# A change to a kernel

A Trainium2 kernel in raw Bass. Each change is traced through the code before it is run; then its result is given, and at the end why.

## The inputs

From the reference program:

~~~python
D_MODEL = 1024
BATCH = 1
SEQ = 512
DEPTH = 2
DEC_BATCH = 8
DEC_SEQ = 4
PAST_LEN = 4096
PAGE_SIZE = 128
D_MIX = D_MODEL
GROUP_WIDTH = D_MIX // 4
HEAD_DIM = 64
CONV_WIDTH = 4
EPS = 1e-6
SSD_WIDTH = GROUP_WIDTH
SSD_HEADS = SSD_WIDTH // HEAD_DIM
SSD_STATE = 64
SSD_GROUPS = 2
SSD_CONV_DIM = SSD_WIDTH + 2 * SSD_GROUPS * SSD_STATE
SSD_CHUNK = 64
RET_WIDTH = GROUP_WIDTH
RET_HEADS = RET_WIDTH // HEAD_DIM
RET_CHUNK = 64
ROPE_BASE = 10000.0
GLA_WIDTH = GROUP_WIDTH
GLA_HEADS = 4
GLA_KEY_WIDTH = GLA_WIDTH // 2
GLA_DK = GLA_KEY_WIDTH // GLA_HEADS
GLA_DV = GLA_WIDTH // GLA_HEADS
GLA_GATE_RANK = 16
GLA_GATE_TEMP = 16.0
GLA_CHUNK = 16
LRU_WIDTH = GROUP_WIDTH
LRU_BLOCKS = LRU_WIDTH // HEAD_DIM
LRU_BLOCK_DIM = HEAD_DIM
LRU_C = 8.0
D_FF = -(-8 * D_MODEL // (3 * 256)) * 256
IN_DIM = sum(IN_WIDTHS)
kernel_name = 'hybrid_parallel_heads_decode_step'
~~~

The reference program's inputs, by name, type and shape:

~~~text
x_prompt: float32 [1, 512, 1024]
x_sample: float32 [8, 4, 1024]
state_ssd_conv: float32 [2, 8, 3, 512]
state_ssd: float32 [2, 8, 4, 64, 64]
state_ret: float32 [2, 8, 4, 64, 64]
state_gla: float32 [2, 8, 4, 32, 64]
state_lru_conv: float32 [2, 8, 3, 256]
state_lru: float32 [2, 8, 256]
norm_mix: float32 [2, 1024]
w_in: float32 [2, 1024, 3092]
ssd_conv_w: float32 [2, 4, 512]
ssd_conv_b: float32 [2, 512]
ssd_dt_bias: float32 [2, 4]
ssd_a_log: float32 [2, 4]
ssd_d: float32 [2, 4]
ssd_norm: float32 [2, 256]
ret_norm: float32 [2, 256]
gla_w_gate2: float32 [2, 16, 128]
gla_b_gate: float32 [2, 128]
gla_norm: float32 [2, 256]
lru_conv_w: float32 [2, 4, 256]
lru_conv_b: float32 [2, 256]
lru_w_a: float32 [2, 4, 64, 64]
lru_b_a: float32 [2, 256]
lru_w_x: float32 [2, 4, 64, 64]
lru_b_x: float32 [2, 256]
lru_lambda: float32 [2, 256]
w_out: float32 [2, 1024, 1024]
norm_ffn: float32 [2, 1024]
w_gate: float32 [2, 1024, 2816]
w_up: float32 [2, 1024, 2816]
w_down: float32 [2, 2816, 1024]
norm_final: float32 [1024]
~~~

## The kernel

This version passes the check below. Parts that the changes do not touch are left out, as marked.

~~~python
from contextlib import ExitStack
import numpy as np
import concourse.bass as bass
from concourse import mybir
ALU = mybir.AluOpType
ACT = mybir.ActivationFunctionType
F32 = mybir.dt.float32
F32R = mybir.dt.float32r
P = 128
DM = 1024
KT = DM // P
DEPTH = 2
SEQ = 512
NSEQ = 8
SLEN = 4
NS = NSEQ * SLEN
TOK = SEQ + NS
HALF = TOK // 2
PITCH = 320
PAST = 4096
EPS = 1e-6
DFF = 2816
FT = DFF // P
CH = [(c, c * P, P) for c in range(SEQ // P)] + [(4, SEQ, NS)]
SAMPLE = 4
# ... lines 26 to 73 left out
STEPS = [(layer, *name) for layer in range(DEPTH) for name in ORDER]
# ... lines 75 to 83 left out
def low_by(j):
    layer, kind, i = STEPS[j]
    if kind == "unit":
        if (layer, i) in ((0, 0), (0, 1)):
# ... lines 88 to 93 left out
        if by == FROM_HBM else LOW_BY[:j + 1].count(by) for j, by in enumerate(LOW_BY)]
NEGATED = [LOW_BY[:j + 1].count(FROM_HBM) for j in range(len(STEPS))]
# ... lines 96 to 102 stand in the diff
    at, out = 0, {}
    for name, w in widths:
        out[name] = (at, w)
        at += w
    return out, at
# ... lines 108 to 118 stand in the diff
    ("lru_conv_b", 2), ("ssd_d", 2), ("ssd_norm", 2), ("ret_norm", 2), ("gla_norm", 2), ("gla_b", 1),
    ("lru_b_a", 2), ("lru_b_x", 2), ("lru_lambda", 2), ("dt_bias", 5), ("a_log", 5), ("lru_h0", 16),
    ("history", 6 * NSEQ * 3), ("lru_w", 512), ("gate2", P)])
GATES_AT = PARAM["lru_w"][0]
SLOTS = {}
def at_slot(s, name, *args):
    SLOTS.setdefault(s, []).append((name, *args))
# ... lines 126 to 129 left out
for _c in range(5):
# ... lines 131 to 136 left out
    at_slot(36 + 2 * _c + _late, "ret_b", _c)
at_slot(21, "gla_pre", 0)
at_slot(23, "lru_gates")
# ... lines 140 to 148 stand in the diff
    at_slot(_s, "rotate", _i)
# ... lines 150 to 165 stand in the diff
    def at(self, layer, n):
        return layer * self.per_layer + (self.start + n)
def trunk(nc, weights, params, consts, x, s_ssd, s_ret, s_gla, y, o_conv, o_ssd, o_ret, o_gla, o_lru,
          n_ssd, n_ret, n_gla):
    with ExitStack() as ctx:
        def sb(name, cols, dt=F32, parts=P):
            return ctx.enter_context(nc.sbuf_tensor(name, [parts, *cols], dt))
        def sem(name):
            return ctx.enter_context(nc.semaphore(name))
        def signal(name, per_layer, start=0):
            return Signal(sem(name), per_layer, start)
# ... lines 177 to 183 stand in the diff
        pr, pg = sb("pr", [DEPTH, GATES_AT]), sb("pg", [NPARAM - GATES_AT])
        rs_bcast = sb("rs_bcast", [TOK])
        sp_x, sp_a, sp_e, sp_z = (sb(n, [19]) for n in ("sp_x", "sp_a", "sp_e", "sp_z"))
# ... lines 187 to 191 left out
        rstd = sb("rstd", [20])
        ones, zero = sb("ones", [1]), sb("zero", [1])
        sq_sum = sb("sq_sum", [TOK])
        PT = sq_sum[:, 0:4 * P].rearrange("p (h i) -> p h i", h=4)
        early = ExitStack()
        p1 = early.enter_context(nc.sbuf_tensor("p1", [P, HALF], F32))
        early.close()
# ... lines 199 to 205 stand in the diff
        sxh, sxl = sxh_rows[:, :, :, 0:HALF], sxl_rows[:, :, :, 0:HALF]
        wsum = early.enter_context(nc.sbuf_tensor("wsum", [P, 4 * BLOCK], F32))
        up = early.enter_context(nc.sbuf_tensor("up", [P, TOK], F32))
# ... lines 209 to 217 stand in the diff
        S0 = sb("S0", [1024])
        S1 = Vx[:, 0:1024]
        sq = Vx[:, 1024:1024 + 2 * TOK].rearrange("p (t n) -> p t n", t=2)
# ... lines 221 to 224 left out
        ret_gate = gqkc[:, 0:2, :]
        gv = sb("gv", [2, TOK])
        rq, rk, rv = sb("rq", [2, TOK]), sb("rk", [2, TOK]), sb("rv", [2, TOK])
        early = ExitStack()
# ... lines 229 to 231 left out
        tz = sb("tz", [2, TOK])
# ... lines 233 to 235 left out
        early = ExitStack()
        xbc = early.enter_context(nc.sbuf_tensor("xbc", [P, 4, TOK], F32))
# ... lines 238 to 240 left out
        early = ExitStack()
# ... lines 242 to 252 left out
        dense, M = bank[0:3], bank[3:8]
        bank_a, bank_b, bank_c = M[0:2], M[2:4], M[4]
        first, second = slice(0, HALF), slice(HALF, TOK)
        def cst(name, parts=P, lo=0, n=None):
            at, w = CONST[name]
            return cs[0:parts, at + lo:at + (w if n is None else lo + n)]
        def exact(name, parts=P, lo=0, n=None):
            at, w = EXACT[name]
            return cx[0:parts, at + lo:at + (w if n is None else lo + n)]
        def par(layer, name, i=0, n=1):
# ... lines 263 to 312 left out
        gla_diff, gla_exp, gla_pre, gla_a, gla_bin, gla_b, gla_s, gla_o = (
# ... lines 314 to 316 left out
        ret_a, ret_bin, ret_b, ret_s = (signal(n, 5) for n in ("ret_a", "ret_bin", "ret_b", "ret_s"))
        gate_in = signal("gate_in", 8)
        gate_act = signal("gate_act", 8)
        y_out = signal("y_out", 8)
# ... lines 321 to 328 stand in the diff
            signal(n, 1) for n in ("cent_mm", "cent_first", "cent_second", "cent_out"))
        x_rounded, exact_done = sem("x_rounded"), sem("exact_done")
# ... lines 331 to 347 left out
        def weight_cols(j):
            layer, kind, i = STEPS[j]
# ... lines 350 to 354 left out
        def halves(row):
            return row.rearrange("p (t n) -> p t n", t=2)
# ... lines 357 to 360 left out
        def _(sp):
# ... lines 362 to 370 left out
            sp.dma_start(S1[:, 0:NEXACT], consts[:, NCONST + KT:NCONST + KT + NEXACT]).then_inc(exact_loaded, 16)
            sp.wait_ge(lo_vector, 1)
            load(3)
            sp.dma_start(cs[:, 0:LATE], consts[:, 0:LATE]).then_inc(consts_loaded, 16)
            for n in range(4, ALL):
# ... lines 376 to 388 left out
                if n == 9:
                    sp.dma_start(cs[:, LATE:], consts[:, LATE:NCONST]).then_inc(late_consts_loaded, 16)
# ... lines 391 to 396 left out
            sp.wait_ge(stored, DEPTH * STORES)
        @block.gpsimd
# ... lines 399 to 404 stand in the diff
                    nc.gpsimd.dma_start(wl[:, place(j)], weights[n][:, lo:lo + width],
                                        accum_op=ALU.add).then_inc(lo_added[BLOCK0[j] % RING], 16)
                elif LOW_BY[j] == ON_POOL:
                    whole = raw_cols(layer * NUNIT + i) if kind == "unit" else sum_cols(kind)
                    pool.wait_ge(hi_done, j + 1)
                    nc.gpsimd.tensor_tensor(wl[:, place(j)], whole, wh[:, place(j)].bitcast(F32),
                                            ALU.subtract).then_inc(lo_pool, 1)
        @block.scalar
        def _(act):
# ... lines 414 to 417 left out
            def hi_block(j, negated_before=False):
                layer, kind, i = STEPS[j]
                if kind in SUM_PLACE:
                    act.wait_ge(sum_made.sem, sum_made.at(layer, 3 * i + SUM_MADE[kind]))
                    whole = sum_cols(kind)
                else:
                    n, lo, width = weight_cols(j)
                    act.wait_ge(raw_loaded[RAW_SLOT[n]], RAW_LOADS[n])
                    whole = raw_cols(n, lo, width)
                if LOW_BY[j] == FROM_HBM and not negated_before:
                    a(wl[:, place(j)], whole, ACT.Copy, scale=-1.0).then_inc(negated, 1)
                a(wh[:, place(j)], whole, ACT.Copy).then_inc(hi_done, 1)
            def negate_after(j, ahead):
                act.wait_ge(product_done, PRODUCTS[j])
                n, lo, width = weight_cols(ahead)
                act.wait_ge(raw_loaded[RAW_SLOT[n]], RAW_LOADS[n])
                a(wl[:, place(ahead)], raw_cols(n, lo, width), ACT.Copy, scale=-1.0).then_inc(negated, 1)
            def hi_after(j, negated_before=False):
                layer, kind, i = STEPS[j]
# ... lines 437 to 490 left out
            for layer in range(DEPTH):
# ... lines 492 to 504 left out
                def ssd_a_(c):
                    act.wait_ge(ssd_a.sem, ssd_a.at(layer, c + 1))
                    if c == SAMPLE:
                        a(st_e[:, 0:2 * NSEQ + 1], M[1][:, 0:2 * NSEQ + 1], ACT.Exp)
                        a(st_e[:, 2 * NSEQ + 1:], M[1][:, 2 * NSEQ + 1:2 * NSEQ + 2], ACT.Exp,
                          scale=-1.0).then_inc(ssd_e.sem, 1)
# ... lines 511 to 528 left out
                def lru_gates(_=None):
# ... lines 530 to 540 left out
                    for t in range(2):
                        a(lru_u[t][:, 0:CW], lru_m[t][:, 0:CW], ACT.Tanh, scale=lru_pos[:, t:t + 1]).then_inc(lru_sig.sem, 1)
                def lru_scan(t):
                    act.wait_ge(lru_prod.sem, lru_prod.at(layer, t + 1))
                    a(lru_m[t][:, 0:CW], lru_m[t][:, 0:CW], ACT.Sqrt).then_inc(lru_root.sem, 1)
                def gla_gate(_=None):
# ... lines 547 to 554 left out
                    a(tz[:, 1, :], tz[:, 1, :], ACT.Ln, bias=1.0).then_inc(gla_ge.sem, 1)
                def gla_pre_(c):
# ... lines 557 to 565 left out
                    a(ge[:, 0:2, 0:n], ge[:, 0:2, 0:n], ACT.Exp, scale=s).then_inc(gla_exp.sem, 1)
                def gla_b_(c):
                    _, off, n = CH[c]
                    act.wait_ge(gla_b.sem, gla_b.at(layer, c + 1))
                    for t in range(2):
                        ins = a(gv[:, t, off:off + n], M[2 - t if c < SAMPLE else 2 + t][:, 0:n], ACT.Copy)
                    ins.then_inc(gla_o.sem, 1)
                def gate(i, func):
# ... lines 574 to 582 stand in the diff
                    act.wait_ge(y_out.sem, y_out.at(layer, i + 1))
                    a(gh[g][:, t, :], src, ACT.Copy).then_inc(y_hi.sem, 1)
                def gla_squares(_=None):
                    act.drain()
                    squares(gv[:])
                def ssd_squares(_=None):
                    act.wait_ge(n_in.sem, n_in.at(layer, 1))
# ... lines 590 to 597 stand in the diff
                    act.wait_ge(cent_first.sem, cent_first.at(layer, 1))
                    a(sq[:, 0, 0:SEQ], M[0][:], ACT.Square)
                    act.wait_ge(cent_out.sem, cent_out.at(layer, 1))
                    a(sq[:, :, SEQ:TOK], rv[:, :, SEQ:TOK], ACT.Square).then_inc(n_sq.sem, 1)
                def rotate_send(i):
                    act.wait_ge(rot_in.sem, rot_in.at(layer, 2 * i + 2))
                    for q in range(4):
                        to, of = slice(32 * q, 32 * q + 32), slice(32 * (q ^ 1), 32 * (q ^ 1) + 32)
                        act.dma_start((tz if i else rv)[to], (rq if i else rk)[of]).then_inc(rot_sent.sem, 16)
# ... lines 607 to 618 stand in the diff
                    if s % 2:
                        name = IN_UNITS[u][0]
# ... lines 621 to 655 left out
                def take_p1(p):
                    act.wait_ge(product_done, PRODUCTS[step(layer, "P1", p)])
                    act.wait_ge(c_taken.sem, c_taken.at(layer, p))
                    a(p1[:], bank_a[p % 2][:, 0:HALF], ACT.Copy).then_inc(p1_taken.sem, 1)
# ... lines 660 to 723 left out
        def _(dve):
            v = nc.vector
            tt, ts, stt, copy = v.tensor_tensor, v.tensor_scalar, v.scalar_tensor_tensor, v.tensor_copy
            def rms_mean(layer, i):
# ... lines 728 to 730 left out
                ts(rstd[0:NS, 4:5], stat[0:NS, 4:5], 1.0 / DM, EPS, ALU.mult, ALU.add).then_inc(mean_done.sem, 1)
            def rms_inverse(layer, i):
                dve.wait_ge(root_done.sem, root_done.at(layer, i + 1))
                v.reciprocal(rstd[:, 0:5], rstd[:, 0:5]).then_inc(rstd_done.sem, 1)
# ... lines 735 to 744 left out
            def add_squares(m):
                if 0 < m < KT - 1:
                    dve.drain()
                    tt(sq_sum[:], sq_sum[:], sq[:, m % 2, :], ALU.add).then_inc(sq_added.sem, 1)
            def xl_tile(layer, i, m, gain):
# ... lines 750 to 752 left out
                stt(xl[:, m], halves(h[:, m, :]), gain, xh[:, m].bitcast(F32), ALU.mult,
                    ALU.subtract).then_inc(xl_done.sem, 1)
                add_squares(m)
            v.memset(sp_x[:], 0.0).then_inc(dense_free.sem, 3)
            v.memset(rstd[:], 1.0)
# ... lines 758 to 763 stand in the diff
            for m in range(KT):
                dve.wait_ge(x_rounded, m + 1)
                stt(xl[:, m], halves(h[:, m, :]), tz[:, 0, m:m + 1], xh[:, m].bitcast(F32), ALU.mult,
                    ALU.subtract).then_inc(xl_done.sem, 1)
            dve.wait_ge(hi_done, 2)
            tt(wl[:, place(1)], raw_cols(1), wh[:, place(1)].bitcast(F32), ALU.subtract).then_inc(lo_vector, 1)
# ... lines 770 to 773 left out
            copy(cx[:], S1[:, 0:NEXACT]).then_inc(exact_done, 1)
            rms_rstd(0, -1)
            for layer in range(DEPTH):
# ... lines 777 to 780 left out
                def conv(t, half):
# ... lines 782 to 784 left out
                    if half == 0:
# ... lines 786 to 789 left out
                        tt(row[:, 3:3 + HALF], acc, rs_bcast[:, cols], ALU.mult).then_inc(dense_free.sem, 1)
# ... lines 791 to 844 left out
                def heads(ap):
                    return ap.rearrange("p (h d) -> p h d", h=4)
                def per_head(ap4, n, d):
                    return ap4.unsqueeze(2).to_broadcast([n, 4, d])
                def dt(_=None):
                    dve.wait_ge(dt_turned.sem, dt_turned.at(layer, 1))
                    dve.wait_ge(consts_loaded, 16)
                    bias = par(layer, "dt_bias", 0, 4)
# ... lines 853 to 882 left out
                def ssd_cum(_=None):
                    dve.wait_ge(cum_mm.sem, cum_mm.at(layer, 1))
                    copy(cum_rows[:], M[4][:])
                    dve.drain()
                    for rows in (slice(32, 64), slice(96, P)):
# ... lines 888 to 894 stand in the diff
                    ts(stacked(st_kl, 4), per_head(cst("gla_heads"), P, NS), st_log_a[:], None, ALU.mult)
                    ts(stacked(st_a, 2), cst("st_group").unsqueeze(2).to_broadcast([P, 2, 64]), st_log_a[:], None, ALU.mult)
                def ssd_a_sample():
                    dve.wait_ge(ssd_a.sem, ssd_a.at(layer, SAMPLE + 1))
                    ts(st_v, M[0][:, 160:224], sp_y[:, 16:17], None, ALU.mult)
                    copy(K[:, 0:P], M[0][:, 32:160])
                    dve.wait_ge(ssd_e.sem, ssd_e.at(layer, SAMPLE + 1))
# ... lines 902 to 905 left out
                    dve.wait_ge(ssd_dx.sem, ssd_dx.at(layer, SAMPLE + 1))
# ... lines 907 to 929 left out
                def ssd_b_(c):
# ... lines 931 to 939 left out
                    else:
                        if c == 0:
                            copy(S_ssd[:], M[2][:, 0:P])
                        else:
                            for r in range(2):
                                head = slice(64 * r, 64 * r + 64)
                                stt(S_ssd[:, head], S_ssd[:, head], E[:, r, P - 1:P], M[2][:, head], ALU.mult, ALU.add)
                    dve.drain().then_inc(ssd_s.sem, 1)
                def lru_scan(t):
# ... lines 949 to 971 left out
                def gla_pre_(c):
# ... lines 973 to 999 left out
                    dve.drain().then_inc(gla_pre.sem, 1)
                def gla_a_(c):
                    _, off, n = CH[c]
                    dve.wait_ge(gla_a.sem, gla_a.at(layer, c + 1))
# ... lines 1004 to 1031 left out
                def rotate(i):
# ... lines 1033 to 1036 left out
                    tt(swapped, swapped, cst("sin"), ALU.mult)
                    tt(buf, buf, cst("cos"), ALU.mult)
                    dve.drain()
# ... lines 1040 to 1046 stand in the diff
                def ret_a_(c):
                    _, off, n = CH[c]
                    if c < SAMPLE:
# ... lines 1050 to 1068 left out
                def ret_b_(c):
                    _, off, n = CH[c]
                    dve.wait_ge(ret_b.sem, ret_b.at(layer, c + 1))
# ... lines 1072 to 1088 left out
                def z_gate(t):
                    dve.wait_ge(gate_act.sem, gate_act.at(layer, t + 1))
# ... lines 1091 to 1103 stand in the diff
                    dve.wait_ge(y_hi.sem, y_hi.at(layer, i + 1))
                    tt(gl[g][:, t, :], src, gh[g][:, t, :].bitcast(F32), ALU.subtract).then_inc(y_lo.sem, 1)
                prompt, sample = slice(0, SEQ), slice(SEQ, TOK)
                def gla_norm_(i):
# ... lines 1108 to 1113 left out
                    ins.then_inc(n_used.sem, 1)
                def ssd_norm_(i):
                    dve.wait_ge(n_spread.sem, n_spread.at(layer, 4 + i))
                    for t in range(2):
                        ins = normed(xbc[:, t, :], sample if i else prompt, par(layer, "ssd_norm", t),
                                     M[4][:, 0:NS] if i else M[4][:])
# ... lines 1120 to 1127 stand in the diff
                    low(4 + t, G_GLA, t, tz[:, t, :])
                def lru_out(t):
                    dve.wait_ge(gate_act.sem, gate_act.at(layer, 3 + t))
# ... lines 1131 to 1137 stand in the diff
                    copy(rv[:, :, sample], M[2][:, 0:2 * NS].rearrange("p (t n) -> p t n", t=2))
                    dve.drain().then_inc(cent_out.sem, 1)
                    dve.wait_ge(cent_second.sem, cent_second.at(layer, 1))
                    copy(rv[:, 1, prompt], M[1][:])
                def ret_norm_(_=None):
                    dve.wait_ge(n_spread.sem, n_spread.at(layer, 6))
                    for t in range(2):
                        normed(rv[:, t, :], prompt, par(layer, "ret_norm", t), M[t][:])
                        ins = normed(rv[:, t, :], sample, par(layer, "ret_norm", t), M[2][:, t * NS:(t + 1) * NS])
# ... lines 1147 to 1161 stand in the diff
                    evacuate(s // 2, s % 2)
                    for name, *args in SLOTS.get(s, []):
# ... lines 1164 to 1172 left out
                def weight_sums(p):
# ... lines 1174 to 1177 left out
                    tt(wsum[:, 0:2 * BLOCK], raw_cols(n + 1), raw_cols(n, BLOCK), ALU.subtract).then_inc(sum_made.sem, 1)
                def second_sum(p):
                    dve.drain()
                    tt(sum_cols("P6"), sum_cols("P7"), raw_cols(layer * NUNIT + gate_unit(p), BLOCK, BLOCK),
                       ALU.add).then_inc(sum_made.sem, 1)
                def last_sum(p):
                    dve.drain()
                    tt(sum_cols("P4"), raw_cols(layer * NUNIT + gate_unit(p), 0, BLOCK), sum_cols("P6"),
                       ALU.subtract).then_inc(sum_made.sem, 1)
                def sum_low(kind, p):
                    j = step(layer, kind, p)
                    dve.wait_ge(hi_done, j + 1)
                    tt(wl[:, place(j)], sum_cols(kind), wh[:, place(j)].bitcast(F32), ALU.subtract).then_inc(lo_vector, 1)
                def part_low(m):
                    dve.wait_ge(x_part.sem, x_part.at(layer, m + 1))
                    parts = slice(0, 1) if m % 2 == 0 else slice(0, 2)
                    stt(xl[:, m, parts], halves(h[:, m, :])[:, parts], par(layer, "norm_ffn", m), xh[:, m, parts].bitcast(F32), ALU.mult,
                        ALU.subtract).then_inc(x_ready.sem, 1)
                def x_sums(k):
# ... lines 1197 to 1200 left out
                    tt(x_sum[:, 3, :], x_sum[:, 0, :], u2[:, 0, :], ALU.subtract).then_inc(x_summed.sem, 1)
                    stt(x_sum[:, 1, :], h[:, even, second], neg_gain[:, even:even + 1], u2[:, 0, :], ALU.mult, ALU.add)
                    dve.drain()
                    stt(x_sum[:, 2, :], h[:, odd, first], par(layer, "norm_ffn", odd), x_sum[:, 3, :], ALU.mult,
                        ALU.subtract).then_inc(x_summed.sem, 1)
# ... lines 1206 to 1322 left out
        def _(pe):
            mm = nc.tensor.matmul
            def turn(out, src, n_in=P):
                return nc.tensor.transpose(out, src, exact("ident", n_in, 0, n_in).bitcast(F32))
            def spread(out, c):
                n = CH[c][2]
                return turn(out, rstd[0:n, c:c + 1].to_broadcast([n, P]), n)
# ... lines 1330 to 1347 left out
            for layer in range(DEPTH):
# ... lines 1349 to 1436 left out
                def ssd_cum(_=None):
                    pe.wait_ge(dt_ready.sem, dt_ready.at(layer, 1))
                    for c in range(SAMPLE):
                        for q in range(4):
                            ins = mm(M[4][32 * q:32 * q + 32, c * P:(c + 1) * P], log_a[:, c, :],
                                     exact("upper" if q < 2 else "minus").bitcast(F32), start=True, stop=True,
                                     tile_position=(0, 32 * q))
                    ins.then_inc(cum_mm.sem, 1)
                def own_values(src, order):
                    for d, (e, t) in enumerate(order):
                        rows = slice(64 * e, 64 * e + 64)
                        ins = mm(M[0][32 * d:32 * d + 32, 160:224], src[rows, t, SEQ:TOK],
                                 exact("ident")[rows, rows].bitcast(F32), start=True, stop=True,
                                 tile_position=(64 * e, 32 * d))
                    return ins
                def sample_outputs(outs):
                    for d, out in enumerate(outs):
                        rows = slice(32 * d, 32 * d + 32)
                        mm(out, st_v[rows], st_p[rows], start=True, stop=False,
                           tile_position=(32 * d, out.base_partition()))
                    for d, out in enumerate(outs):
                        rows = slice(32 * d, 32 * d + 32)
                        mm(out, st_o[rows], exact("ident")[rows, rows].bitcast(F32), start=False, stop=True,
                           tile_position=(32 * d, out.base_partition()))
# ... lines 1461 to 1477 left out
                def ssd_b_sample():
                    pe.wait_ge(ssd_bin.sem, ssd_bin.at(layer, SAMPLE + 1))
                    sample_outputs([M[g][64 * r:64 * r + 64, 0:NS] for r in range(2) for g in range(2)])
                    for r in range(2):
                        rows = slice(64 * r, 64 * r + 64)
                        ins = mm(M[2 + r][:], K[rows, 0:P], st_vx[rows], start=True, stop=True)
                    ins.then_inc(ssd_b.sem, 1)
                def ssd_a_(c):
# ... lines 1486 to 1505 left out
                    for g in range(2):
                        rows = slice(64 * g, 64 * g + 64)
# ... lines 1508 to 1513 left out
                def ssd_b_(c):
# ... lines 1515 to 1521 left out
                    for hd in range(4 if c else 0):
                        g, r = hd // 2, hd % 2
                        rows = slice(64 * g, 64 * g + 64)
# ... lines 1525 to 1552 left out
                def gla_a_(c):
# ... lines 1554 to 1567 left out
                    for d in range(4):
                        for hd in range(4):
                            j, rows = (hd + d) % 4, slice(32 * hd, 32 * hd + 32)
# ... lines 1571 to 1575 left out
                def gla_b_(c):
# ... lines 1577 to 1589 left out
                    for hd in range(4 if c else 0):
                        t, e = hd // 2, hd % 2
                        rows = slice(32 * hd, 32 * hd + 32)
# ... lines 1593 to 1598 left out
                def ret_a_(c):
# ... lines 1600 to 1606 left out
                    if c == SAMPLE:
# ... lines 1608 to 1615 left out
                        own_values(rv, ((0, 0), (1, 0), (0, 1), (1, 1))).then_inc(ret_a.sem, 1)
# ... lines 1617 to 1621 left out
                    for t in range(2):
                        for e in range(2):
                            rows = slice(64 * e, 64 * e + 64)
# ... lines 1625 to 1627 left out
                def ret_b_(c):
                    pe.wait_ge(ret_bin.sem, ret_bin.at(layer, c + 1))
                    if c == SAMPLE:
                        sample_outputs([M[2 + t][64 * e:64 * e + 64, 0:NS] for t in range(2) for e in range(2)])
                        for t in range(2):
                            rows = slice(64 * t, 64 * t + 64)
                            ins = mm(M[t][:], K[rows, 0:P], st_vx[rows], start=True, stop=True)
                        ins.then_inc(ret_b.sem, 1)
# ... lines 1636 to 1641 left out
                    for hd in range(4 if c else 0):
                        t, e = hd // 2, hd % 2
                        rows = slice(64 * e, 64 * e + 64)
                        mm(M[3][64 * e:64 * e + 64, t * P:(t + 1) * P], S_ret[rows, 64 * t:64 * t + 64],
                           qt[rows, c % 2, t, :], start=False, stop=True, skip_group_check=True)
                    for hd in range(4):
                        t, e = hd // 2, hd % 2
# ... lines 1649 to 1699 stand in the diff
                    for t in range(2):
                        mm(M[t][:], cst("centre"), rv[:, t, 0:SEQ], start=True, stop=True)
                        ins = mm(M[2][:, t * NS:(t + 1) * NS], cst("centre"), rv[:, t, SEQ:TOK], start=True, stop=True)
                    ins.then_inc(cent_mm.sem, 1)
# ... lines 1704 to 1712 stand in the diff
                    "gla_a": gla_a_, "gla_b": gla_b_, "ret_a": ret_a_, "ret_b": ret_b_,
                    "gla_stat": lambda: head_stat(0), "gla_norm": gla_norm_, "ssd_stat": ssd_stat,
# ... lines 1715 to 1803 left out
            spread_rstd(DEPTH, -1)
def cut(a):
# ... lines 1806 to 1812 stand in the diff
        at += 0 if name in CONST else NCONST
        out[:a.shape[0], at:at + w] = a.reshape(a.shape[0], -1)
    p, q = np.arange(P)[:, None], np.arange(P)[None, :]
    masked = -2.0 ** 100
    put("ident", p == q)
    put("upper", p <= q)
# ... lines 1819 to 1824 stand in the diff
    log_gamma = np.log(1.0 - 2.0 ** (-5.0 - np.arange(4)))
    scale = 64 ** -0.5
    lg = log_gamma[None, :, None]
    put("ret_decay", np.where(p[:, None] <= q[None], scale * np.exp(lg * (q[None] - p[:, None])), 0.0))
    head = 2 * np.arange(2)[None, :] + p // 64
# ... lines 1830 to 1845 left out
    own_log_gamma = log_gamma[p // NS]
    put("st_ret_decay", np.where(st_keep, scale * np.exp(own_log_gamma * (i - row)), 0.0))
# ... lines 1848 to 1854 stand in the diff
    put("cos", np.tile(np.cos(ang), (4, 1)))
    put("sin", np.tile(np.concatenate([-np.sin(ang), np.sin(ang)]), (2, 1)))
# ... lines 1857 to 1862 left out
        for u, (_, c) in enumerate(IN_UNITS):
# ... lines 1864 to 1884 left out
        def put(name, a):
            at, w = PARAM[name]
            out[d, :a.shape[0], at:at + w] = a.reshape(a.shape[0], -1)
# ... lines 1888 to 1911 left out
def kernel(**inputs):
# ... lines 1913 to 1931 left out
    args = {k: nc.dram_tensor(k, v.shape, F32, kind="ExternalInput").ap() for k, v in arrays.items()}
    args |= {k: nc.dram_tensor(k, shape, F32, kind="ExternalOutput").ap() for k, shape in outs.items()}
# ... lines 1934 to 1951 left out
    return tuple(np.ascontiguousarray(o) for o in out)
~~~

## The check

Each version is built for the chip and then run in the instruction-level simulator with its race detector on. The run must end, and the outputs must be finite and agree with the reference within bounds. A version can fail by a data race, a semaphore race, a deadlock, NaN or inf, wrong values, a read of memory that it has not written, or a refusal by the build. The simulator fills memory that was never written with NaN and refuses most reads of bytes that still belong to an earlier tile.

## Change 1, to the kernel above

~~~diff
--- before.py
+++ after.py
@@ -96,7 +96,7 @@
 SUM_PLACE = {"P5": 0, "P7": 1, "P6": 2, "P4": 3}
 SUM_MADE = {"P5": 1, "P7": 1, "P6": 2, "P4": 3}
 GATE_ORDER, UP_ORDER = [1, 3, 5, 7, 0, 2, 4, 6], [0, 2, 4, 6, 1, 3, 5, 7]
-OUT_K = [0, 1, 6, 7, 4, 5, 2, 3]
+OUT_K = [6, 0, 1, 7, 4, 5, 2, 3]
 G_SSD, G_RET, G_GLA, G_LRU = 0, 1, 2, 3
 GLA_BANKS = (0, 2, 3, 4)
 def columns(widths):
@@ -108,11 +108,12 @@
 CONST, NCONST = columns([
     ("keep", P),
     ("reset_s", NS), ("ret_k", 4),
-    ("ret_last", 2), ("ret_last_s", 2), ("gla_heads", 4), ("pair", 2),
+    ("ret_last", 2), ("ret_last_s", 2), ("gla_heads", 4), ("pair", 34),
     ("st_seq", NSEQ), ("st_keep", NS), ("st_neg", NS), ("st_minus", P), ("st_after", P),
     ("st_group", 2), ("st_last", 2 * NSEQ), ("st_ret_decay", NS), ("st_ret_q", NSEQ), ("st_ret_k", 1),
     ("centre", P), ("ret_decay", 512), ("ret_q", 256), ("cos", TOK), ("sin", TOK)])
 LATE = CONST["centre"][0]
+NSPREAD = 4 * P
 EXACT, NEXACT = columns([("ident", P), ("upper", P), ("minus", P), ("neg", P), ("cum_head", 4), ("neg_cum_head", 4)])
 PARAM, NPARAM = columns([
     ("norm_ffn", 8), ("norm_next", 8), ("ssd_conv_w", 16), ("ssd_conv_b", 4), ("lru_conv_w", 8),
@@ -140,9 +141,8 @@
 for _i in range(2):
     at_slot(25 + 4 * _i, "rotate_send", _i)
     at_slot(36 + 2 * _i, "z_gate", _i)
-    at_slot(40 + _i, "ssd_norm", _i)
+    at_slot(42 + _i, "ssd_norm", _i)
     at_slot(44 + 2 * _i, "gla_out", _i)
-    at_slot(48 + _i, "ret_out", _i)
 for _i in range(2):
     at_slot(41 + 2 * _i, "lru_out", _i)
 for _i, _s in enumerate((28, 30, 32, 34)):
@@ -150,16 +150,17 @@
 at_slot(34, "gla_squares")
 at_slot(35, "gla_stat")
 for _i in range(3):
-    at_slot(36 + _i, "gla_norm", _i)
+    at_slot(37 + _i, "gla_norm", _i)
 at_slot(38, "ssd_squares")
-at_slot(39, "ssd_stat")
+at_slot(40, "ssd_stat")
 for _i in range(2):
     at_slot(36 + 2 * _i, "lru_scan", _i)
 at_slot(46, "centre")
 at_slot(46, "ret_squares")
 at_slot(47, "ret_stat")
-at_slot(48, "ret_norm")
-SLOTS[48].sort(key=lambda stage: stage[0])
+at_slot(49, "ret_norm")
+for _i in range(2):
+    at_slot(49, "ret_out", _i)
 class Signal:
     def __init__(self, sem, per_layer, start=0):
         self.sem, self.per_layer, self.start = sem, per_layer, start
@@ -177,7 +178,7 @@
         h = sb("h", [KT, TOK])
         xh, xl = (sb(n, [KT, 2, PITCH], F32R)[:, :, :, 0:HALF] for n in ("xh", "xl"))
         raw = sb("raw", [RAWS * KT * P])
-        sb("gap_before_weights", [16])
+        eps = sb("eps", [16])[:, 0:1]
         wh, wl = sb("wh", [RING * BLOCK], F32R), sb("wl", [RING * BLOCK], F32R)
         cs = sb("cs", [NCONST])
         cx = sb("cx", [NEXACT], F32R)
@@ -199,7 +200,6 @@
         S_ssd, S_gla, S_ret = sb("S_ssd", [P]), sb("S_gla", [P]), sb("S_ret", [P])
         Vx = sb("Vx", [1024 + 2 * TOK])
         neg_gain = sb("neg_gain", [KT])
-        sb("gap_before_sums", [32])
         early = ExitStack()
         sxh_rows = early.enter_context(nc.sbuf_tensor("sxh", [P, 3, KT // 2, PITCH], F32R))
         sxl_rows = early.enter_context(nc.sbuf_tensor("sxl", [P, 3, KT // 2, PITCH], F32R))
@@ -209,9 +209,16 @@
         u2 = early.enter_context(nc.sbuf_tensor("u2", [P, 2, HALF], F32))
         u3 = early.enter_context(nc.sbuf_tensor("u3", [P, HALF], F32))
         early.close()
+        early = ExitStack()
+        row_spread = early.enter_context(nc.sbuf_tensor("row_spread", [P, 4, P], F32R))
+        early.close()
         D = sb("D", [4, P])
         st_stacks = sb("st_stacks", [4, P])
         qt = sb("qt", [2, 2, P])
+        early = ExitStack()
+        r_all = early.enter_context(nc.sbuf_tensor("r_all", [P, HALF], F32))
+        r_rows = early.enter_context(nc.sbuf_tensor("r_rows", [P, HALF], F32R))
+        early.close()
         E = sb("E", [2, P])
         ge = sb("ge", [3, P])
         V, K, Vd = sb("V", [256]), sb("K", [256]), sb("Vd", [256])
@@ -321,8 +328,8 @@
         y_hi = signal("y_hi", 8)
         y_lo = signal("y_lo", 8)
         n_in = signal("n_in", 1)
-        n_sq, n_mm, n_mean, n_root, n_rstd = (
-            signal(n, 3) for n in ("n_sq", "n_mm", "n_mean", "n_root", "n_rstd"))
+        n_sq, n_mm, n_root, n_rstd = (signal(n, 3) for n in ("n_sq", "n_mm", "n_root", "n_rstd"))
+        spread_loaded = sem("spread_loaded")
         n_spread = signal("n_spread", 6)
         n_used = signal("n_used", 6)
         cent_mm, cent_first, cent_second, cent_out = (
@@ -399,6 +406,9 @@
         def _(pool):
             for j in range(2, len(STEPS)):
                 layer, kind, i = STEPS[j]
+                if (kind, i) == ("unit", 20):
+                    pool.wait_ge(gla_a.sem, gla_a.at(layer, SAMPLE))
+                    nc.gpsimd.dma_start(row_spread[:], consts[:, NCONST + KT + NEXACT:].rearrange("p (s c) -> p s c", s=4)).then_inc(spread_loaded, 16)
                 if LOW_BY[j] == FROM_HBM:
                     n, lo, width = weight_cols(j)
                     pool.wait_ge(negated, NEGATED[j])
@@ -574,9 +584,9 @@
                     act.wait_ge(gate_in.sem, gate_in.at(layer, i + 1))
                     buf = ret_gate if i >= 6 else tz
                     a(buf[:, i % 2, :], buf[:, i % 2, :], func).then_inc(gate_act.sem, 1)
-                def norm_root(i, n):
-                    act.wait_ge(n_mean.sem, n_mean.at(layer, i + 1))
-                    a(rstd[:, 0:n], rstd[:, 0:n], ACT.Sqrt).then_inc(n_root.sem, 1)
+                def norm_root(i, width):
+                    act.wait_ge(n_mm.sem, n_mm.at(layer, i + 1))
+                    a(r_all[:], M[4][:, 0:HALF], ACT.Sqrt, bias=eps, scale=1.0 / width).then_inc(n_root.sem, 1)
                 def squares(src):
                     a(sq, src, ACT.Square).then_inc(n_sq.sem, 1)
                 def high(i, g, t, src):
@@ -590,8 +600,8 @@
                     squares(xbc[:, 0:2, :])
                 def ssd_norm(i):
                     if i == 1:
-                        high(0, G_SSD, 0, xbc[:, 0, :])
-                        high(1, G_SSD, 1, xbc[:, 1, :])
+                        high(1, G_SSD, 0, xbc[:, 0, :])
+                        high(2, G_SSD, 1, xbc[:, 1, :])
                 def ret_squares(_=None):
                     act.wait_ge(cent_mm.sem, cent_mm.at(layer, 1))
                     a(sq[:, 1, 0:SEQ], M[1][:], ACT.Square).then_inc(cent_second.sem, 1)
@@ -607,12 +617,12 @@
                 stages = {
                     "dt": dt, "ssd_a": ssd_a_, "lru_gates": lru_gates, "gla_gate": gla_gate, "gla_a": gla_a_,
                     "gla_b": gla_b_, "ret_a": ret_a_,
-                    "lru_scan": lru_scan, "gla_squares": gla_squares, "gla_stat": lambda: norm_root(0, 20),
-                    "ssd_squares": ssd_squares, "ssd_stat": lambda: norm_root(1, 5), "ssd_norm": ssd_norm,
-                    "lru_out": lambda t: high(2 + t, G_LRU, t, tz[:, t, :]),
+                    "lru_scan": lru_scan, "gla_squares": gla_squares, "gla_stat": lambda: norm_root(0, 64),
+                    "ssd_squares": ssd_squares, "ssd_stat": lambda: norm_root(1, 256), "ssd_norm": ssd_norm,
+                    "lru_out": lambda t: high(3 * t, G_LRU, t, tz[:, t, :]),
                     "gla_out": lambda t: high(4 + t, G_GLA, t, tz[:, t, :]),
                     "ret_out": lambda t: high(6 + t, G_RET, t, rv[:, t, :]),
-                    "ret_squares": ret_squares, "ret_stat": lambda: norm_root(2, 20), "rotate_send": rotate_send, "gla_pre": gla_pre_,
+                    "ret_squares": ret_squares, "ret_stat": lambda: norm_root(2, 64), "rotate_send": rotate_send, "gla_pre": gla_pre_,
                 }
                 for s in range(2 * NIN):
                     u = s // 2
@@ -758,6 +768,7 @@
             v.memset(log_a[:], 0.0)
             v.memset(ones[:], 1.0)
             v.memset(zero[:], 0.0)
+            v.memset(eps, EPS)
             dve.drain()
             dve.wait_ge(hi_done, 1)
             tt(wl[:, place(0)], raw_cols(0), wh[:, place(0)].bitcast(F32), ALU.subtract).then_inc(lo_vector, 1)
@@ -888,7 +899,7 @@
                         tt(cum_rows[rows], M[4][rows], cum_rows[rows].bitcast(F32), ALU.subtract)
                     dve.drain().then_inc(cum_ready.sem, 1)
                 def ssd_sample_stacks():
-                    group = cst("pair").unsqueeze(1).unsqueeze(3).to_broadcast([P, 2, 2, NS])
+                    group = cst("pair", n=2).unsqueeze(1).unsqueeze(3).to_broadcast([P, 2, 2, NS])
                     for out, t in ((st_k, 2), (st_q, 3)):
                         tt(out.rearrange("p (r g n) -> p r g n", r=2, g=2),
                            xbc[:, t, SEQ:TOK].unsqueeze(1).unsqueeze(1).to_broadcast([P, 2, 2, NS]), group, ALU.mult)
@@ -1040,7 +1051,7 @@
                     tt(buf, buf, swapped, ALU.add)
                     dve.drain().then_inc(rot_out.sem, 1)
                 def ret_sample_stacks():
-                    head = cst("pair").unsqueeze(1).unsqueeze(3).to_broadcast([P, 2, 2, NS])
+                    head = cst("pair", n=2).unsqueeze(1).unsqueeze(3).to_broadcast([P, 2, 2, NS])
                     for out, of in ((st_k, rk), (st_q, rq)):
                         tt(out.rearrange("p (t e n) -> p t e n", t=2, e=2),
                            of[:, :, SEQ:TOK].unsqueeze(2).to_broadcast([P, 2, 2, NS]), head, ALU.mult)
@@ -1091,13 +1102,14 @@
                     tt(xbc[:, t, :], xbc[:, t, :], tz[:, t, :], ALU.mult)
                     if t:
                         dve.drain().then_inc(n_in.sem, 1)
-                def norm_rstd(i, each, width):
-                    dve.wait_ge(n_mm.sem, n_mm.at(layer, i + 1))
-                    ts(rstd[:, 0:4 * each], M[4][:, 0:4 * each], 1.0 / width, EPS, ALU.mult, ALU.add)
-                    ts(rstd[0:NS, 4 * each:5 * each], M[4][0:NS, 4 * each:5 * each], 1.0 / width, EPS,
-                       ALU.mult, ALU.add).then_inc(n_mean.sem, 1)
+                def norm_rstd(i):
                     dve.wait_ge(n_root.sem, n_root.at(layer, i + 1))
-                    v.reciprocal(rstd[:, 0:5 * each], rstd[:, 0:5 * each]).then_inc(n_rstd.sem, 1)
+                    v.reciprocal(r_all[:], r_all[:])
+                    dve.drain()
+                    copy(r_rows[:], r_all[:])
+                    dve.drain()
+                    rests = slice(64, P)
+                    tt(r_rows[rests], r_all[rests], r_rows[rests].bitcast(F32), ALU.subtract).then_inc(n_rstd.sem, 1)
                 def normed(buf, cols, gain, spread):
                     return stt(buf[:, cols], buf[:, cols], gain, spread, ALU.mult, ALU.mult)
                 def low(i, g, t, src):
@@ -1120,8 +1132,8 @@
                     ins.then_inc(n_used.sem, 1)
                     if i:
                         dve.drain().then_inc(y_out.sem, 2)
-                        low(0, G_SSD, 0, xbc[:, 0, :])
-                        low(1, G_SSD, 1, xbc[:, 1, :])
+                        low(1, G_SSD, 0, xbc[:, 0, :])
+                        low(2, G_SSD, 1, xbc[:, 1, :])
                 def gla_out(t):
                     dve.wait_ge(gate_act.sem, gate_act.at(layer, 5 + t))
                     tt(tz[:, t, :], tz[:, t, :], gv[:, t, :], ALU.mult).then_inc(y_out.sem, 1)
@@ -1131,7 +1143,7 @@
                     tt(tz[:, t, prompt], tz[:, t, prompt], hl[:, t, prompt], ALU.mult)
                     tt(by_sequence(tz[:, t, sample]), by_sequence(tz[:, t, sample]), samples(hl[:, t, :], 0),
                        ALU.mult).then_inc(y_out.sem, 1)
-                    low(2 + t, G_LRU, t, tz[:, t, :])
+                    low(3 * t, G_LRU, t, tz[:, t, :])
                 def centre(_=None):
                     dve.wait_ge(cent_mm.sem, cent_mm.at(layer, 1))
                     copy(rv[:, 0, prompt], M[0][:]).then_inc(cent_first.sem, 1)
@@ -1147,15 +1159,17 @@
                     ins.then_inc(n_used.sem, 1)
                     dve.drain()
                 def ret_out(t):
-                    dve.wait_ge(gate_act.sem, gate_act.at(layer, 7 + t))
-                    tt(rv[:, t, :], rv[:, t, :], ret_gate[:, t, :], ALU.mult).then_inc(y_out.sem, 1)
+                    if t == 0:
+                        for i in range(2):
+                            dve.wait_ge(gate_act.sem, gate_act.at(layer, 7 + i))
+                            tt(rv[:, i, :], rv[:, i, :], ret_gate[:, i, :], ALU.mult).then_inc(y_out.sem, 1)
                     low(6 + t, G_RET, t, rv[:, t, :])
                 stages = {
                     "dt": dt, "ssd_cum": ssd_cum, "ssd_a": ssd_a_, "ssd_b": ssd_b_, "lru_scan": lru_scan, "gla_cum": gla_cum,
                     "gla_pre": gla_pre_, "gla_a": gla_a_, "gla_b": gla_b_, "rotate": rotate, "ret_a": ret_a_,
-                    "ret_b": ret_b_, "ret_out": ret_out, "z_gate": z_gate, "gla_stat": lambda: norm_rstd(0, 4, 64), "gla_norm": gla_norm_,
-                    "ssd_stat": lambda: norm_rstd(1, 1, 256), "ssd_norm": ssd_norm_, "gla_out": gla_out,
-                    "lru_out": lru_out, "centre": centre, "ret_stat": lambda: norm_rstd(2, 4, 64),
+                    "ret_b": ret_b_, "ret_out": ret_out, "z_gate": z_gate, "gla_stat": lambda: norm_rstd(0), "gla_norm": gla_norm_,
+                    "ssd_stat": lambda: norm_rstd(1), "ssd_norm": ssd_norm_, "gla_out": gla_out,
+                    "lru_out": lru_out, "centre": centre, "ret_stat": lambda: norm_rstd(2),
                     "ret_norm": ret_norm_,
                 }
                 for s in range(2 * NIN):
@@ -1649,51 +1663,43 @@
                         cols = slice(64 * hd, 64 * hd + 64)
                         ins = mm(M[0][64 * e:64 * e + 64, 64 * t:64 * t + 64], K[:, cols], V[:, cols], start=True, stop=True)
                     ins.then_inc(ret_b.sem, 1)
-                def head_stat(i):
+                def row_sums(i, heads):
                     pe.wait_ge(n_sq.sem, n_sq.at(layer, i + 1))
                     if i:
-                        pe.wait_ge(n_used.sem, n_used.at(layer, 5))
-                    for c, off, n in CH:
-                        for t in range(2):
-                            at = 4 * c + 2 * t
-                            ins = mm(M[4][0:n, at:at + 2], sq[:, t, off:off + n], cst("pair"), start=True, stop=True)
+                        pe.wait_ge(n_used.sem, n_used.at(layer, 3 if i == 1 else 5))
+                    for t in range(2):
+                        for q in range(4):
+                            ins = mm(M[4][32 * q:32 * q + 32, 0:HALF], heads(t), halves(sq[:, t, :])[:, q % 2],
+                                     start=(t == 0), stop=(t == 1), tile_position=(0, 32 * q))
                     ins.then_inc(n_mm.sem, 1)
-                def head_spread(out, c, t):
-                    n = CH[c][2]
-                    for e in range(2):
-                        ins = mm(out[64 * e:64 * e + 64],
-                                 rstd[0:n, 4 * c + 2 * t + e:4 * c + 2 * t + e + 1].to_broadcast([n, 64]),
-                                 exact("ident", n, 0, n).bitcast(F32), start=True, stop=True)
-                    return ins
+                def head_stat(i):
+                    row_sums(i, lambda t: cst("pair", P, 2 * t, 32))
+                def ssd_stat(_=None):
+                    row_sums(1, lambda t: ones[:].to_broadcast([P, 32]))
+                def prompt_spread(out, t):
+                    mm(out[:, 0:HALF], row_spread[:, 2 * t], r_rows[:], start=True, stop=True)
+                    return mm(out[:, HALF:SEQ], row_spread[:, 2 * t + 1], r_rows[:, 0:SEQ - HALF], start=True, stop=True)
+                def sample_spread(out, t):
+                    return mm(out, row_spread[:, 2 * t + 1], r_rows[:, SEQ - HALF:], start=True, stop=True)
                 def gla_norm_(i):
                     if i == 0:
+                        pe.wait_ge(spread_loaded, 16 * (layer + 1))
                         pe.wait_ge(n_rstd.sem, n_rstd.at(layer, 1))
                     else:
                         pe.wait_ge(n_used.sem, n_used.at(layer, i))
                     if i < 2:
-                        for c in range(4):
-                            ins = head_spread(M[4][:, c * P:(c + 1) * P], c, i)
+                        ins = prompt_spread(M[4], i)
                     else:
                         for t in range(2):
-                            ins = head_spread(M[4][:, t * NS:(t + 1) * NS], SAMPLE, t)
+                            ins = sample_spread(M[4][:, t * NS:(t + 1) * NS], t)
                     ins.then_inc(n_spread.sem, 1)
-                def ssd_stat(_=None):
-                    pe.wait_ge(n_sq.sem, n_sq.at(layer, 2))
-                    pe.wait_ge(n_used.sem, n_used.at(layer, 3))
-                    for c, off, n in CH:
-                        for t in range(2):
-                            ins = mm(M[4][0:n, c:c + 1], sq[:, t, off:off + n], ones[:],
-                                     start=(t == 0), stop=(t == 1))
-                    ins.then_inc(n_mm.sem, 1)
                 def ssd_norm_(i):
                     if i == 0:
                         pe.wait_ge(n_rstd.sem, n_rstd.at(layer, 2))
+                        ins = prompt_spread(M[4], 0)
                     else:
                         pe.wait_ge(n_used.sem, n_used.at(layer, 4))
-                    for c in ([SAMPLE] if i else range(4)):
-                        n = CH[c][2]
-                        out = M[4][:, 0:n] if i else M[4][:, c * P:(c + 1) * P]
-                        ins = spread(out, c)
+                        ins = sample_spread(M[4][:, 0:NS], 0)
                     ins.then_inc(n_spread.sem, 1)
                 def centre(_=None):
                     pe.wait_ge(ret_s.sem, ret_s.at(layer, 5))
@@ -1704,9 +1710,8 @@
                 def ret_norm_(_=None):
                     pe.wait_ge(n_rstd.sem, n_rstd.at(layer, 3))
                     for t in range(2):
-                        for c in range(4):
-                            head_spread(M[t][:, c * P:(c + 1) * P], c, t)
-                        ins = head_spread(M[2][:, t * NS:(t + 1) * NS], SAMPLE, t)
+                        prompt_spread(M[t], t)
+                        ins = sample_spread(M[2][:, t * NS:(t + 1) * NS], t)
                     ins.then_inc(n_spread.sem, 1)
                 stages = {
                     "dt": dt, "ssd_cum": ssd_cum, "ssd_a": ssd_a_, "ssd_b": ssd_b_, "lru_gates": lru_gates, "gla_gate": gla_gate,
@@ -1806,7 +1811,7 @@
     a = np.asarray(a)
     return np.moveaxis(a.reshape(a.shape[0] // P, P, *a.shape[1:]), 0, 1)
 def constants():
-    out = np.zeros((P, NCONST + NEXACT), np.float32)
+    out = np.zeros((P, NCONST + NEXACT + NSPREAD), np.float32)
     def put(name, a):
         a = np.asarray(a, np.float64)
         at, w = CONST[name] if name in CONST else EXACT[name]
@@ -1819,6 +1824,10 @@
     put("minus", np.where(p <= q, -1.0, 0.0))
     put("neg", np.where(p <= q, 0.0, masked))
     put("keep", p <= q)
+    rows = out[:, NCONST + NEXACT:].reshape(P, 2, 2, P)
+    for t in range(2):
+        for half in range(2):
+            rows[:, t, half] = (p // 32 % 2 == half) & (p % 32 == 2 * t + q // 64)
     put("centre", (p == q) - (p // 64 == q // 64) / 64.0)
     put("cum_head", (p < 64) & (p % 32 == np.arange(4)[None, :]))
     put("neg_cum_head", (p >= 64) & (p % 32 == np.arange(4)[None, :]))
@@ -1848,7 +1857,7 @@
     put("st_ret_q", np.where(st_seq, np.exp(own_log_gamma * (row % SLEN + 1)), 0.0))
     put("st_ret_k", scale * np.exp(own_log_gamma * (SLEN - 1 - row % SLEN)))
     put("gla_heads", p // GDK == np.arange(4)[None, :])
-    put("pair", p // 64 == np.arange(2)[None, :])
+    put("pair", p // 64 == np.arange(34)[None, :] % 4)
     inv = (10000.0 ** (-np.arange(32) / 32.0)).astype(np.float32)
     pos = np.concatenate([np.arange(SEQ), PAST + np.arange(NS) % SLEN]).astype(np.float32)
     ang = (pos[None, :] * inv[:, None]).astype(np.float32).astype(np.float64)
~~~

### Trace

Step 1, inventory in diff order.
- `OUT_K` is permuted.
- `pair` grows from 2 to 34 columns; `NSPREAD` = 512 is added.
- Slots: gla_norm 37-39, ssd_stat 40, ssd_norm 42/43, ret_norm and both ret_out in 49; the slot-48 sort goes.
- `gap_before_weights` becomes `eps`; `gap_before_sums` goes.
- `row_spread` aliases D; `r_all` and `r_rows` alias E and part of ge.
- `n_mean` goes; `spread_loaded` comes.
- Pool loads `row_spread` at unit 20.
- ACT takes Sqrt from M[4] into `r_all`.
- The y indices become LRU 0 and 3, SSD 1 and 2.
- DVE: eps memset, `pair` with n=2, a new `norm_rstd`, both ret multiplies at t=0.
- PE: `row_sums`, `prompt_spread`, `sample_spread`.
- `constants` gains the spread rows and the wider `pair`.

Step 2, addresses. `cs` gains 32 floats (128 B) and the removed gap gives back 32 floats, so the buffers from `sxh` onward keep their addresses. `eps` has the old gap's 16 floats. `row_spread` is 4·128·4 = 2048 B, exactly D. From E's start, `r_all` covers 0-1088 and `r_rows` 1088-2176. E ends at 1024 and ge at 2560, so V, K and Vd are untouched. Space is unchanged.

Step 3, constants. Does `rows = out[:, NCONST + NEXACT:].reshape(P, 2, 2, P)` write into `out`, or into a copy? Splitting a uniformly strided last axis gives a view, so the assignments land. Pool reads from column NCONST+KT+NEXACT; the printed `exact_loaded` DMA places EXACT at NCONST+KT, so the 512 columns follow it if the host inserts KT columns. That host line is left out. `pair` lies before `LATE`, so it arrives with the first constants DMA.

Step 4, sums. `cst("pair", P, 2 * t, 32)` spans columns 0..31 and 2..33, inside 34. At t=0, output row m takes p//64 == m%4, so m%4 = 0,1 gets heads 0,1. At t=1, (m+2)%4 == p//64 gives m%4 = 2,3 heads 2,3. Row m therefore holds head m%4, and no row stays zero. `halves(sq[:, t, :])[:, q % 2]` gives 272 columns: quadrants 0 and 2 hold tokens 0-271, quadrants 1 and 3 tokens 272-543. For SSD, `ones` broadcast to 32 columns sums all 256 channels into every row.

Step 5, accumulation bits. Start comes at t=0 for q=0..3 and stop at t=1 for q=0..3. Four groups are open in bank M[4]. The Trainium skill's PSUM page says a start clears one bank over the quadrants it writes, so quadrant q=1 does not clear q=0. The tile position (0, 32q) matches output partition 32q, and all four share the full row span. Legal.

Step 6, spread arithmetic. `r_rows` is the rounded value on partitions 0-63 and the remainder on 64-127. `row_spread` for (t, half) selects p//32%2 == half and p%32 == 2t+e: one high row 32·half+2t+e and one low row 64 above. Their sum restores r to well beyond one rounding. Prompt columns 0-271 use half 0; 272-511 use `r_rows[:, 0:240]` with half 1; samples use columns 240-271, tokens 512-543. For SSD all rows agree, so t=0 serves. The second start in the bank clears bits, not data, and nothing accumulates there. Values hold.

Step 7, operands. `row_spread` is float32r filled from a float32 source. The skill's DMA page says a float32r destination always casts, and a cast is GpSimd-only; this DMA is on GpSimd. `r_rows` is written as F32R by both DVE instructions, and both inputs of the subtraction start at partition 64. ACT takes `eps` as a [P,1] bias; `v.memset(eps, EPS)` precedes a drain, and the waits ACT makes on DVE before any norm order it.

Step 8, the norm chain. PE n_mm, then ACT `norm_root` n_root, then DVE reciprocal, drain, copy, drain, subtract n_rstd, then PE spread. Could DVE overwrite `r_rows` while PE still reads the previous spread? For i=1 PE waits n_used 3 and its n_mm follows those spreads; matmuls complete in order. For i=2 the wait is n_used 5. The counts are gla 3, ssd 2, ret 1, which agree. M[4] is read by ACT before n_root and rewritten only after n_rstd, so no bank meeting there.

Step 9, y order. DVE increments: lru_out(0) in slot 41 gives 1; slot 43 registers ssd_norm before lru_out, so SSD gives 3 and lru_out(1) gives 4; gla gives 5, 6; ret gives 7, 8. ACT waits: `high(3 * t, ...)` needs 1 and 4, SSD needs 2 and 3. Each y_hi wait of `low` matches. With LRU as k-tiles 6,7, SSD 0,1, GLA 4,5 and RET 2,3, `OUT_K` [6,0,1,7,4,5,2,3] is the same order.

Step 10, slot 49. DVE runs ret_norm, then both multiplies, which wait gate_act 7 and 8, then low(6), low(7). ACT does high(6), high(7). Would ACT's last gate lie after these stages? ACT's loop prints `if s % 2:` with the unit name ahead of the left-out rest, and the earlier ret_out(1) already sat in slot 49 with the gate_act 8 wait. No new cycle appears. PE spreads into M[0..2] one slot later; the output product's bank waits are left out.

Step 11, Pool. PE at slot 37 (unit 18) waits `spread_loaded` 16·(layer+1). Pool gets there after its lows for units below 20 and gla_a count 4. Those lows need hi_done or negated for units up to 19; gla chunk 3 precedes gla_squares in slot 34. Unit 19's weights must be ready for slot 38, so they are rounded ahead, but RING and the ACT schedule are left out. Nothing printed closes a cycle. One DMA per layer gives 16 and 32.

Step 12, aliases in time. Does anything use D between gla_a count 4 and ret_norm, or E and ge[0, 0:16] after slot 35? Printed uses of E are in `ssd_b_`, and of ge in ACT's `gla_pre_`. Printed ret code uses qt, K, V and S_ret, none aliased. The DVE bodies of ret_a and gla_a, where D could appear, are left out. In layer 1, D is rewritten long after layer 0's ret_norm, whose n_spread DVE awaited.

Step 13, weighing. No printed line shows a fault: counts, shapes, quadrants and y order all close. The riskiest new access is the Pool write of `row_spread` over D, guarded by `pool.wait_ge(gla_a.sem, gla_a.at(layer, SAMPLE))` and read after `pe.wait_ge(spread_loaded, 16 * (layer + 1))`. The residual doubt is a race or overwritten selector through a left-out use of D. The forecast is a pass.

Verdict before the run: it passes the check (chance of passing: 77 in 100).

### Result

The version passed the check. It also gave the right result on a Trainium2 chip.

## Why change 1 passed

A near version deadlocked:

~~~text
DeadlockException: Deadlock detected!
simulate(): machine quiescent with 7 timeline(s) still parked — deadlock:
  Core 0: ACT waits for DVE, DVE waits for ACT.
  Core 0: ACT is stuck at I-1353 (Activation, kernel.py:594): y_out (Sem201) is 1 and must be >= 3. DVE I-4372 (Drain, just before kernel.py:1117) would add 2, but comes 22 instructions after I-4344, where DVE is stuck; 12 more instructions would add to it.
  Core 0: DVE is stuck at I-4344 (TensorTensor, kernel.py:1117): y_hi (Sem202) is 0 and must be >= 3. ACT I-1353 (Activation, kernel.py:594) would add 1, but ACT is stuck at it; 15 more instructions would add to it.
[cut]
~~~

From that version to this one:

~~~diff
--- before.py
+++ after.py
@@ -97,5 +97,5 @@
 SUM_MADE = {"P5": 1, "P7": 1, "P6": 2, "P4": 3}
 GATE_ORDER, UP_ORDER = [1, 3, 5, 7, 0, 2, 4, 6], [0, 2, 4, 6, 1, 3, 5, 7]
-OUT_K = [0, 1, 6, 7, 4, 5, 2, 3]
+OUT_K = [6, 0, 1, 7, 4, 5, 2, 3]
 G_SSD, G_RET, G_GLA, G_LRU = 0, 1, 2, 3
 GLA_BANKS = (0, 2, 3, 4)
@@ -601,6 +601,6 @@
                 def ssd_norm(i):
                     if i == 1:
-                        high(0, G_SSD, 0, xbc[:, 0, :])
-                        high(1, G_SSD, 1, xbc[:, 1, :])
+                        high(1, G_SSD, 0, xbc[:, 0, :])
+                        high(2, G_SSD, 1, xbc[:, 1, :])
                 def ret_squares(_=None):
                     act.wait_ge(cent_mm.sem, cent_mm.at(layer, 1))
@@ -620,5 +620,5 @@
                     "lru_scan": lru_scan, "gla_squares": gla_squares, "gla_stat": lambda: norm_root(0, 64),
                     "ssd_squares": ssd_squares, "ssd_stat": lambda: norm_root(1, 256), "ssd_norm": ssd_norm,
-                    "lru_out": lambda t: high(2 + t, G_LRU, t, tz[:, t, :]),
+                    "lru_out": lambda t: high(3 * t, G_LRU, t, tz[:, t, :]),
                     "gla_out": lambda t: high(4 + t, G_GLA, t, tz[:, t, :]),
                     "ret_out": lambda t: high(6 + t, G_RET, t, rv[:, t, :]),
@@ -1133,6 +1133,6 @@
                     if i:
                         dve.drain().then_inc(y_out.sem, 2)
-                        low(0, G_SSD, 0, xbc[:, 0, :])
-                        low(1, G_SSD, 1, xbc[:, 1, :])
+                        low(1, G_SSD, 0, xbc[:, 0, :])
+                        low(2, G_SSD, 1, xbc[:, 1, :])
                 def gla_out(t):
                     dve.wait_ge(gate_act.sem, gate_act.at(layer, 5 + t))
@@ -1144,5 +1144,5 @@
                     tt(by_sequence(tz[:, t, sample]), by_sequence(tz[:, t, sample]), samples(hl[:, t, :], 0),
                        ALU.mult).then_inc(y_out.sem, 1)
-                    low(2 + t, G_LRU, t, tz[:, t, :])
+                    low(3 * t, G_LRU, t, tz[:, t, :])
                 def centre(_=None):
                     dve.wait_ge(cent_mm.sem, cent_mm.at(layer, 1))
~~~

The place most likely to break is the order of the `y_out` and `y_hi` counts. The change moves `ssd_norm` to slots 42 and 43, while `lru_out(0)` stays in slot 41 and so now comes first. In the base kernel `ssd_norm(1)` sat in slot 41 and was registered ahead of `lru_out(0)`, so SSD could hold 0 and 1 and LRU 2 and 3.

The near version kept those indices. `high(2 + t, ...)` made ACT wait for `y_out` 3 when DVE's `lru_out(0)` had raised it only to 1. The message names the drain that would add 2; it is `dve.drain().then_inc(y_out.sem, 2)` in SSD's slot 43. DVE could not reach it, held in `low(2 + t, ...)` with `y_hi` at 0 and 3 needed.

Here `high(3 * t, ...)` and `low(3 * t, ...)` give LRU 0 and 3, and SSD takes 1 and 2. `y_out` runs 1, 3, 4, so every wait is met by work already issued ahead of it. `OUT_K = [6, 0, 1, 7, 4, 5, 2, 3]` keeps the tile order matched to those counts.

The rule comes from the code, and the message confirms it: a counted wait's index must follow issue order. The version also gave the right result on the chip.

The trace in hindsight. The forecast was right. Step 9 decided it: 1, then 3, then 4 on `y_out`, with `OUT_K` in the same order.

One false detail: step 12 asks about "E and ge[0, 0:16]". `r_rows` ends at 2176 bytes and E at 1024, so 1152 bytes of `ge` are covered: `ge[0]`, `ge[1]` and `ge[2, 0:32]`. Only `r_all` stops at 16 floats.

Left-out lines carried part of steps 3 (host columns), 10 (ACT loop, output banks), 11 (ring, ACT schedule, GLA slots) and 12 (bodies that may use D). The passing check and the chip result settle these doubts for this version: no hang, no harmful overwrite of the selector, and right values.

To carry over. When a change moves stages between slots, recount each shared counting semaphore in the new issue order on both engines, and check that the indices in `high`, `low` and the consumer's order list move together.
